# A change to a kernel

A Trainium2 kernel in Tile. Each change is traced through the code before it is run; then its result is given, and at the end why.

## The inputs

From the reference program:

~~~python
D_MODEL = 2048
BATCH = 1
SEQ = 512
DEPTH = 1
CHUNK = 64
HEAD_DIM = 128
N_HEADS_SB = 8
N_HEADS_FOX = 8
W_SB = N_HEADS_SB * HEAD_DIM
W_FOX = N_HEADS_FOX * HEAD_DIM
MIX_WIDTH = W_SB + W_FOX
IN_COLS = 3 * W_SB + 3 * W_FOX + N_HEADS_FOX
D_FF = 4 * D_MODEL
Q_BLOCK = 128
EPS = 1e-6
kernel_name = "hybrid_stickbreaking_fox_block"
_drawn_inputs = setup_inputs
def setup_inputs(seed: int = 0) -> dict:
    key = jax.random.key(seed)
    ks = jax.random.split(key, 12)
    f32 = jnp.float32
    x = jax.random.normal(ks[0], (BATCH, SEQ, D_MODEL), f32)
    g_attn = 1.0 + 0.05 * jax.random.normal(ks[1], (DEPTH, D_MODEL), f32)
    w_in = jax.random.normal(ks[2], (DEPTH, D_MODEL, IN_COLS), f32) * D_MODEL ** -0.5
    b_f = jax.random.uniform(ks[3], (DEPTH, N_HEADS_FOX), f32, 1.0, 4.0)
    g_out_sb = 1.0 + 0.05 * jax.random.normal(ks[4], (DEPTH, W_SB), f32)
    g_out_fox = 1.0 + 0.05 * jax.random.normal(ks[5], (DEPTH, W_FOX), f32)
    w_out = jax.random.normal(ks[6], (DEPTH, MIX_WIDTH, D_MODEL), f32) * MIX_WIDTH ** -0.5
    g_mlp = 1.0 + 0.05 * jax.random.normal(ks[7], (DEPTH, D_MODEL), f32)
    w_up = jax.random.normal(ks[8], (DEPTH, D_MODEL, D_FF), f32) * D_MODEL ** -0.5
    w_down = jax.random.normal(ks[9], (DEPTH, D_FF, D_MODEL), f32) * D_FF ** -0.5
    g_final = 1.0 + 0.05 * jax.random.normal(ks[10], (D_MODEL,), f32)
    return {"x": x, "g_attn": g_attn, "w_in": w_in, "b_f": b_f,
            "g_out_sb": g_out_sb, "g_out_fox": g_out_fox, "w_out": w_out,
            "g_mlp": g_mlp, "w_up": w_up, "w_down": w_down, "g_final": g_final}
def setup_inputs(seed=0):
    import zlib
    import numpy as np
    out = dict(_drawn_inputs(seed))
    spreads = {}
    factors = {}
    for name, (base, spread) in spreads.items():
        noise = np.random.default_rng([zlib.crc32(name.encode()), seed]).standard_normal(out[name].shape)
        drawn = base * np.exp(spread * noise) if base else spread * noise
        out[name] = __import__('jax').numpy.asarray(drawn.astype(out[name].dtype))
    for name, factor in factors.items():
        out[name] = (out[name] * factor).astype(out[name].dtype)
    return out
~~~

## The kernel

This version passes the check below. Parts that the changes do not touch are left out, as marked.

~~~python
from contextlib import ExitStack
import concourse.bass as bass
import concourse.tile as tile
from concourse import mybir
from concourse._compat import with_exitstack
from concourse.masks import make_identity
F32 = mybir.dt.float32
F32R = mybir.dt.float32r
AF = mybir.ActivationFunctionType
ALU = mybir.AluOpType
PSUM = bass.MemoryType.PSUM
P = 128
NT = 512
TB = NT // P
D = 2048
KC = D // P
NH = 8
# ... lines 18 to 21 left out
WSB = NH * P
O1 = 6 * WSB
NU = DFF // P // 2
NV = 3 * P
# ... lines 26 to 28 left out
def block_kernel(ctx, tc, x, g_attn, w_in, b_f, g_out_sb, g_out_fox, w_out, g_mlp, w_up, w_down, g_final, y):
    nc = tc.nc
    pe, act, dve, pool, sp = nc.tensor, nc.scalar, nc.vector, nc.gpsimd, nc.sync
    x = x[0]
    y = y[0]
    w_in, w_out, w_up, w_down = w_in[0], w_out[0], w_up[0], w_down[0]
    cp = ctx.enter_context(tc.tile_pool(name="const", bufs=1))
    wp = ctx.enter_context(tc.tile_pool(name="w", bufs=3))
# ... lines 37 to 41 left out
    lows, last_heads = [None], [None] * 5
    def split(hi, lo, src, scale=None):
        if scale is None:
            ins = act.copy(hi, src)
            lows[0] = dve.tensor_tensor(lo, src, hi.bitcast(F32), op=ALU.subtract)
        else:
            ins = act.mul(hi, src, scale)
# ... lines 49 to 51 left out
    def hi_lo(n):
# ... lines 53 to 56 left out
        return [wp.tile([P, 2 * NT], F32R, tag=f"w{c}", name=f"w{c}")[:, :n] for c in "hl"]
# ... lines 58 to 61 left out
    def rsqrt(out, v, a, b):
        act.activation(a, v, AF.Ln)
        act.activation(a, a, AF.Exp, scale=-0.5)
        dve.scalar_tensor_tensor(b, a, -0.5, v, op0=ALU.mult, op1=ALU.mult)
        dve.tensor_tensor(b, b, a, op=ALU.mult)
        dve.scalar_tensor_tensor(out, b, 1.5, a, op0=ALU.add, op1=ALU.mult)
    def row_rstd(ss, name):
        v = cp.tile([P, TB], F32, name=name + "v")
        dve.tensor_reduce(v, ss, axis=mybir.AxisListType.X, op=ALU.add)
        dve.tensor_scalar(v, v, 1.0 / D, EPS, op0=ALU.mult, op1=ALU.add)
# ... lines 72 to 101 left out
    form1 = ctx.enter_context(tc.tile_pool(name="form1", bufs=1, reuse_waits="tile"))
    h4 = [[form1.tile([P, 4, NT], F32R, tag=EARLY[2 * i + j], name=f"h{c}{i}") for j, c in enumerate("HL")] for i in range(KC // 4)]
# ... lines 104 to 107 left out
    K8 = KC // 2
    def v_columns(h):
        return 2 * WSB + h * P if h < NH else o0 + 2 * WSB + (h - NH) * P
    class Plan:
        def __init__(self):
            self.jobs = []
        def at(self, t, f, *args):
            self.jobs.append((t, len(self.jobs), f, args))
        def run(self):
            for _, _, f, args in sorted(self.jobs, key=lambda j: j[:2]):
                f(*args)
    class Piece:
        def __init__(self, src, a, b):
            self.src, self.a, self.b = src, a, b
        def load(self):
            self.raw = wp.tile([P, self.a, self.b], F32, tag="wraw", name="wraw")
            sp.dma_start(self.raw, self.src)
        def source(self):
            return self.raw
        def cast(self):
            self.hi, self.lo = (w.rearrange("p (a b) -> p a b", a=self.a) for w in hi_lo(self.a * self.b))
            act.copy(self.hi, self.source())
        def low(self):
            lows[0] = dve.tensor_tensor(self.lo, self.source(), self.hi.bitcast(F32), op=ALU.subtract)
        def plan(self, plan, load, cast, low):
            plan.at(load, self.load)
            plan.at(cast, self.cast)
            plan.at(low, self.low)
            return self
    def q_piece(i, which, half):
        h = order[i]
        c0 = (o0 if h >= NH else 0) + h % NH * P + which * WSB
        return Piece(w_in[half * K8 * P:(half + 1) * K8 * P, c0:c0 + P].rearrange("(a p) c -> p a c", p=P), K8, P)
    manual = tc.manual_schedule(engines={pe.engine, act.engine, dve.engine, sp.engine})
    manual.__enter__()
    acc_cms = [tc.tile_pool(name="acca", bufs=2, space=PSUM, reuse_waits="tile")]
    accs = [acc_cms[0].__enter__()]
    acc_turn = [0]
    class acc:
        @staticmethod
        def tile(*args, **kwargs):
            acc_turn[0] += 1
            return accs[1 - acc_turn[0] % 2].tile(*args, **kwargs)
    ps_of = {}
    def project(i, which, piece, half, k0, k1):
        if half == 0 and k0 == 0:
            ps_of[i, which] = acc.tile([P, NT], F32, tag="acc", name="accq")
        for a in range(k0, k1):
            k = half * K8 + a
            mm3(ps_of[i, which], piece.hi[:, a, :], piece.lo[:, a, :], hH[k], hL[k], k == 0, k == KC - 1)
    gp_cm = tc.tile_pool(name="gp", bufs=1, reuse_waits="tile")
# ... lines 159 to 164 stand in the diff
        vq = [stage.enter_context(tc.tile_pool(name="vq0", bufs=1, side="right", reuse_waits="tile"))]
        vps = [stage.enter_context(tc.tile_pool(name=f"v{c}", bufs=1, space=PSUM, reuse_waits="tile")) for c in "xyz"]
        HALVES = slice(0, 4), slice(4, 8)
        x1 = vf.tile([P, 2, K8, 2 * P], F32, tag="e0", name="x1")
        x11, x21 = x1[:, 0], x1[:, 1]
        x12, f5 = (vf.tile([P, K8, 2 * P], F32, tag=f"e{i}", name=name) for i, name in ((1, "x12"), (2, "f5")))
        def bank(c):
            return vps["xyz".index(c)].tile([P, 2, NT], F32, tag=c, name=f"v{c}")
        def vtile(i):
            return vq[min(i, 1)].tile([P, K8, NV], F32, tag=f"q{i}", name=f"q{i}")
        def stored(i):
            return vq[0].tile([P, 2, NV], F32, tag=f"s{i}", name=f"s{i}")
        vrows = w_in.rearrange("(s a p) c -> s p a c", s=2, p=P)
# ... lines 178 to 180 left out
        plan = Plan()
# ... lines 182 to 184 left out
        def load_x(k, n):
            i = k % 4
            sp.dma_start(x_block(k)[:, :, i * P:(i + n) * P], xq[:, :, k * P:(k + n) * P])
# ... lines 188 to 198 left out
        def x_low(k):
            dve.scalar_tensor_tensor(hL[k], turned[k], g_in[:, k:k + 1], hH[k].bitcast(F32), op0=ALU.mult, op1=ALU.subtract)
        def x_more(k):
            dve.tensor_scalar(x1[:, :, k, :], turned[k].rearrange("p (s n) -> p s n", s=2), g_in[:, k:k + 1], None, op0=ALU.mult)
        def x_right(k):
            act.mul(x12[:, k - K8, :], turned[k][:, :2 * P], g_in[:, k:k + 1])
        def x_sum(k):
            dve.scalar_tensor_tensor(f5[:, k - K8, :], turned[k][:, 2 * P:], g_in[:, k:k + 1], x21[:, k - K8, :], op0=ALU.mult, op1=ALU.add)
# ... lines 207 to 211 left out
        w_rows = w_in.rearrange("(s a p) c -> a p s c", s=2, p=P)
        c0, m = v_columns(order[0]), 2 * P + NH
        w_of = {}
        idle_ps = bank("x")
        still = wp.tile([P, 2 * NT], F32R, tag="wh", name="still")[:, :2 * P]
# ... lines 217 to 220 left out
        def keep_busy(n):
            for _ in range(n):
                pe.matmul(idle_ps[:, 0, :2 * P], still[:, :P], still, start=True, stop=True)
        def first_part(j, piece, i, part):
            for t in range(TB):
                ts = slice(t * P, (t + 1) * P)
                a, b = (hH[j], piece.hi) if part == "hh" else (hH[j], piece.lo) if part == "hl" else (hL[j], piece.hi)
                pe.matmul(first_ps[t][:, :m], a[:, ts], b[:, i, :], start=j == 0 and part == "hh", stop=False, skip_group_check=True)
        def first_values(j, piece, i, half):
            for t in (2 * half, 2 * half + 1):
# ... lines 231 to 253 stand in the diff
                 9: ((-2.59, turn_x), (-1.9, "cast"), (-1.85, x_high), (-1.6, x_right), (-1.5, "low"), (-1.4, x_low), (-1.3, x_sum))}
        for j, jobs in early.items():
            for dt, f in jobs:
                if isinstance(f, str):
                    plan.at(mm_at[j] + dt, getattr(pieces[j][0], f))
                else:
                    plan.at(mm_at[j] + dt, f, j)
        for k in range(2, K8):
            t, j = mm_at[k], k + K8
            for jj, dt in ((k, 0.0), (j, step)):
                for half in range(2):
                    plan.at(t + dt + 0.74 * half, first_values, jj, *pieces[jj], half)
            w = pieces[k][0]
            cast, low = (-2.4, -1.4) if k == 2 else (-5.36, -3.91)
# ... lines 268 to 275 stand in the diff
        plan.at(-55, columns, g_in, g_rows, KC)
        for i in range(TB + 1):
            plan.at(mm_at[2 + i] + 0.8, square_x, i // TB, i % TB, idle_ps)
        quads = {1: {}, 2: {}}
        early_11 = []
        def load_rows_of(t_, group, name, a, b=None):
            s, j = int(name[0]) - 1, int(name[1]) - 1
            c0 = v_columns(order[2 if group == 1 else 8]) + j * NV
            b = a if b is None else b
            sp.dma_start(t_[:, b:b + 2], vrows[s][:, a:a + 2, c0:c0 + NV])
        def load_quadrant(group, name, i, rows=range(0, K8, 2)):
# ... lines 287 to 290 left out
        def load_early():
            for half in range(2):
                early_11.append(vf.tile([P, 4, NV], F32, tag=f"e{5 + half}", name="early"))
# ... lines 294 to 297 left out
        TV = mm_at[KC - 1] + step - 0.2
        rows_ = xr.tile([KC + 2 * NH, P], F32, name="rows")
        def load_rows():
            i = 0
            for r in (g[0].rearrange("(h p) -> h p", p=P) for g in (g_mlp, g_out_sb, g_out_fox)):
                sp.dma_start(rows_[i:i + r.shape[0], :], r)
                i += r.shape[0]
            sp.dma_start(bf, b_f.to_broadcast([P, NH]))
        def take_rows():
            columns(g_rest, rows_, KC + 2 * NH)
            dve.tensor_scalar(g_rest[:, KC:], g_rest[:, KC:], -0.5 / P, None, op0=ALU.mult)
        plan.at(mm_at[5] + 0.5, load_rows)
        plan.at(TV + 3.05, take_rows)
        def sums_of_x(p, a):
            out, u, v = {7: (x21, x11, x21), 6: (x11, f5, x11)}[p]
            dve.tensor_tensor(out[:, a], u[:, a], v[:, a], op=ALU.subtract)
# ... lines 314 to 320 left out
        def copy_first(i, ps):
            if i == 0:
                first_v[0] = wp.tile([P, TB, 2 * P], F32, tag="wraw", name="v0")
            act.copy(first_v[0][:, 2 * i:2 * i + 2], ps[:, :, :2 * P])
            act.copy(gates[:, 2 * i:2 * i + 2], ps[:, :, 2 * P:m])
            if i == 1:
                sp.dma_start(vd[0], first_v[0])
        plan.at(TV + 5.1, copy_first, 0, Y)
        plan.at(TV + 7.8, copy_first, 1, Z)
        class Product(Piece):
            def __init__(self, p, group, a, T, first):
                self.p, self.a0, self.T, self.group = p, a, T, group
                self.a, self.b, self.first = 2, NV, first
                self.names = {1: ("11",), 2: ("21",), 3: ("22",), 5: ("11", "12", "11"), 6: ("11", "22", "11"),
                              4: ("21", "21", "11"), 7: ("12", "22", "12")}[p]
# ... lines 336 to 339 left out
            def sum(self):
                out, u, v = (quads[self.group][n][:, self.a0:self.a0 + 4] for n in self.names)
                dve.tensor_tensor(out, u, v, op=ALU.subtract)
            def left(self, k):
                p = self.p
                if p in (1, 2, 4):
                    i, j = {1: (0, 0), 2: (1, 0), 4: (1, 1)}[p]
                    return [h[k + i * K8][:, j * 2 * P:(j + 1) * 2 * P] for h in (hH, hL)]
                return [h[:, k, :] for h in S[p]]
            def multiply(self):
                ps = self.T[0]
                for t in range(2):
                    ts = slice(t * P, (t + 1) * P)
                    for i in range(2):
                        k = self.a0 + i
                        lh, ll = self.left(k)
                        mm3(ps[:, t, :NV], lh[:, ts], ll[:, ts], self.hi[:, i, :], self.lo[:, i, :],
                            self.first and k == 0, k == K8 - 1)
# ... lines 358 to 362 left out
        STARTS[2] = {p: END + i * TP for i, p in enumerate((2, 1, 5, 6, 4, 7, 3))}
# ... lines 364 to 487 left out
        def third():
            return wp.tile([P, 2, NV], F32, tag="wraw", name="s2")
        def open_quads():
            xr_cm.__exit__(None, None, None)
            vq.append(stage.enter_context(tc.tile_pool(name="vq1", bufs=1, side="right", reuse_waits="tile")))
# ... lines 493 to 497 left out
        for group in (1, 2):
# ... lines 499 to 501 left out
            T = {c: [None] for c in "xyz"}
# ... lines 503 to 522 left out
        for piece, load, cast, low in zip(first_pieces, (5.9, 6.0, END + 6 * TP), (21.1, 35.0, END + 7 * TP - 3.5), (22.55, 37.15, END + 7 * TP - 1.5)):
# ... lines 524 to 534 left out
    acc_cms.append(tc.tile_pool(name="accb", bufs=2, space=PSUM, reuse_waits="tile"))
# ... lines 536 to 541 left out
    with tc.tile_pool(name="att", bufs=1, side="right", reuse_waits="tile") as at, \
            tc.tile_pool(name="attp", bufs=1, space=PSUM, reuse_waits="tile") as atp:
# ... lines 544 to 549 left out
        plan = Plan()
# ... lines 551 to 601 left out
        class Head:
            def __init__(self, i):
                self.i, self.h = i, order[i]
# ... lines 605 to 632 left out
            def plan_fox(self, plan, t):
                h = self.h - NH
                def load():
                    self.cb = at.tile([P, NT], F32, tag="ul5", name="cb")
                    sp.dma_start(self.cb, ckd[h:h + 1, :].to_broadcast([P, NT]))
# ... lines 638 to 651 left out
                def scale():
                    dve.reciprocal(self.l, self.l)
                    for i, r in enumerate(rows(self.w)):
                        dve.tensor_scalar(r, r, self.l[:, i:i + 1], None, op0=ALU.mult)
                for dt, f in ((-4.0, load), (10.85, start), (14.6, maxed), (16.8, soft), (20.1, scale)):
# ... lines 657 to 671 left out
            def p_low(self):
                dve.tensor_tensor(self.pl, self.pt[:, :1280], self.ph.bitcast(F32), op=ALU.subtract)
# ... lines 674 to 700 left out
            def square_low(self):
                dve.tensor_tensor(self.sl, self.sq, self.sh.bitcast(F32), op=ALU.subtract)
# ... lines 703 to 710 left out
            def norm_2(self):
                gv = g_sb[:, self.h:self.h + 1] if self.h < NH else g_fx[:, self.h - NH:self.h - NH + 1]
                sq, va, ra = self.sq, self.va, self.ra
                dve.scalar_tensor_tensor(sq, self.q, P * EPS, ra, op0=ALU.add, op1=ALU.mult)
                dve.tensor_tensor(sq, sq, ra, op=ALU.mult)
                dve.scalar_tensor_tensor(va, sq, -3.0 * P, ra, op0=ALU.add, op1=ALU.mult)
                dve.scalar_tensor_tensor(mixed[:, self.h, :], self.os, gv, va, op0=ALU.mult, op1=ALU.mult)
        class WeightSums:
            def __init__(self, m, ds, place):
                self.m, self.ds, self.place, self.n = m, ds, place, len(ds) * NT
            def load(self, sides=(0, 1)):
                if 0 in sides:
                    self.b = self.place()
                    self.q = [self.b[:, i] for i in range(4)]
                for s in sides:
                    src = w_out[(2 * self.m + s) * P:(2 * self.m + s + 1) * P].rearrange("p (j c) -> p j c", j=2)
                    sp.dma_start(self.b[:, 2 * s:2 * s + 2], src[:, :, self.ds[0] * NT:self.ds[0] * NT + self.n])
            def high(self, i):
                self.both = at.tile([P, 2, NT], F32R, tag="thi", name="tboth")
                act.copy(self.both[:, 0], self.q[(0, 2)[i]][:, :NT])
            def low(self, i):
                dve.tensor_tensor(self.both[:, 1], self.q[(0, 2)[i]][:, :NT], self.both[:, 0].bitcast(F32), op=ALU.subtract)
                sp.dma_start(wraws[i][:, self.m // 2, :, self.m % 2], self.both.bitcast(F32))
            def sum(self, i):
                out, u, v = ((0, 1, 0), (1, 3, 1), (3, 3, 0), (2, 2, 3))[i]
                dve.tensor_tensor(self.q[out], self.q[u], self.q[v], op=ALU.subtract)
            def high_6(self):
                self.hi = at.tile([P, 2, NT], F32R, tag="thi", name="thi")[:, 0]
                act.copy(self.hi, self.q[3][:, :NT])
            def low_6(self):
                t2 = self.q[3][:, :NT]
                dve.tensor_tensor(t2.bitcast(F32R), t2, self.hi.bitcast(F32), op=ALU.subtract)
                sp.dma_start(whigh[:, self.m // 2, self.m % 2], self.hi.bitcast(F32))
            def store(self, q0=0, q1=4):
                sp.dma_start(wsums[:, self.m // 2, q0:q1, self.ds[0]:self.ds[0] + len(self.ds), self.m % 2],
                             self.b[:, q0:q1].rearrange("p q (d c) -> p q d c", c=NT))
# ... lines 747 to 769 stand in the diff
                at_ = (23.7, 24.4, 25.1, TPER + 2.4) if n > 8 else [TPER + dt for dt in (2.4, 3.1, 6.4, 7.1)]
                jobs += [(dt, lambda j=j: w.sum(j)) for j, dt in enumerate(at_)] + [(at_[-1] + 0.1, w.store)]
            for dt, f in jobs:
                plan.at(t + dt, f)
        def last_values(pieces, step, t):
            if step == 0 and t == 0:
                banks = [accs[1].tile([P, NT], F32, tag="acc", name="accv") for _ in range(2)]
                now["v"] = [banks[t_ // 2][:, t_ % 2 * 2 * P:(t_ % 2 + 1) * 2 * P] for t_ in range(TB)]
            ts = slice(t * P, (t + 1) * P)
            for i in range(4):
                k = 4 * step + i
                mm3(now["v"][t], hH[k][:, ts], hL[k][:, ts], pieces[step].hi[:, i, :], pieces[step].lo[:, i, :],
                    k == 0 and t % 2 == 0, k == KC - 1)
        def take_last_values():
# ... lines 784 to 786 left out
            last_heads[2] = lows[0]
        TRI, TPER = 0.681, 27.05
        heads = [Head(i) for i in range(2 * NH)]
        T0 = 0.0
        begin_ = [T0 - 21.8] + [T0 + 0.0 + TPER * n for n in range(2 * NH)]
        for n in range(2 * NH + 1):
            t = TPER * n
            i_s, i_o = n - 1, n - 2
            if n < 2 * NH:
                pieces = []
                for a, (which, hf) in enumerate(((0, 0), (0, 1), (1, 0), (1, 1))):
                    if n == 0 and a < 3:
# ... lines 799 to 809 stand in the diff
                    marks = [(2, 0, 2, 16.2), (2, 2, 8, 17.6), (3, 0, 4, 21.6), (3, 4, 8, 24.3)]
                for a, k0, k1, dt in marks:
                    plan.at(t + dt, project, n, (0, 0, 1, 1)[a], pieces[a], a % 2, k0, k1)
                for which, dt in ((0, 21.4 if n else 19.0), (1, TPER + 0.3)):
                    plan.at(t + dt, scale_u, n, which)
                    plan.at(t + dt + 0.75, high_u, n, which)
                    plan.at(t + dt + 1.45, low_u, n, which)
            else:
                pieces = []
                for a in range(4):
                    c = v_columns(order[2 * NH - 2])
                    k0 = 4 * a
                    w = Piece(w_in[k0 * P:(k0 + 4) * P, c:c + 2 * P].rearrange("(a p) c -> p a c", p=P), 4, 2 * P)
                    cast, low = ((-11.7, -6.9), (0.3, 3.3), (9.0, 10.0), (13.0, 14.5))[a]
                    pieces.append(w.plan(plan, t + cast - 16, t + cast, t + low))
                unit = 0
                for a in range(4):
                    for tt in range(TB):
                        dt = 1.45 * unit + (0 if unit < 2 else 1.95) + (0 if unit < 13 else 1.1)
                        plan.at(t + dt, last_values, pieces, a, tt)
                        unit += 1
# ... lines 831 to 864 left out
        for m in range(4):
            whole(m, TPER * 2 * m)
# ... lines 867 to 876 left out
    form2 = ctx.enter_context(tc.tile_pool(name="form2", bufs=1, reuse_waits="tile"))
    class form:
        @staticmethod
        def tile(*args, tag, **kwargs):
            return (form1 if tag in EARLY else form2).tile(*args, tag=tag, **kwargs)
    G_ORDER = (1, 2, 6, 5, 7, 3, 4)
    G = {p: [form.tile([P, NH, 2 * P], F32R, tag=ROOMS[2 * i + c], name=f"g{p}") for c in range(2)]
         for i, p in enumerate(G_ORDER)}
# ... lines 885 to 890 left out
    PAIRS = (0, 1, 4, 5, 6, 7, 2, 3)
    sm = ctx.enter_context(tc.tile_pool(name="sm", bufs=2, reuse_waits="tile"))
    xp_cm = tc.tile_pool(name="xp", bufs=1, reuse_waits="tile")
    xp = xp_cm.__enter__()
    ops, turns = ExitStack(), ExitStack()
    trp = turns.enter_context(tc.tile_pool(name="tr1", bufs=2, space=PSUM, side="right", reuse_waits="tile"))
    xd = [dp.tile([P, TB, NT], F32, name=f"xd{n}") for n in range(4)]
    def a_source(p, c, s=None):
# ... lines 899 to 902 left out
        if p == 6:
            dve.tensor_tensor(s, s, a11, op=ALU.subtract)
        if p == 7:
            dve.tensor_tensor(a21, a11, a21, op=ALU.subtract)
        if p == 3:
            dve.tensor_tensor(a12, a12, s, op=ALU.subtract)
# ... lines 909 to 911 left out
    class Unit:
        def __init__(self, u):
            self.u = u
            cols = slice(2 * u * P, 2 * (u + 1) * P)
            rows_ = w_up.rearrange("(a i p) f -> i p a f", i=2, p=P)
            self.rows = rows_[0][:, :, cols], rows_[1][:, :, cols]
            self.b = []
            if u >= 2:
                self.load(0)
# ... lines 921 to 940 stand in the diff
            return [w.rearrange("p (a b) -> p a b", b=P) for w in hi_lo(2 * NT)]
        def parts(self, p):
            src = self.source(p)
            hi, lo = self.room(p)
            split(hi, lo, src)
            return hi, lo
        def multiply(self, p, parts):
            hi, lo = parts
# ... lines 949 to 954 left out
            if self.both:
                narrow_first = p in (2, 3, 4)
                for narrow in (narrow_first, not narrow_first):
                    for a in PAIRS:
                        last = a == PAIRS[-1] and narrow != narrow_first
                        if narrow:
                            ins = pe.matmul(ps[:, 2 * P:], lo[:, a, :], f_parts(p, a)[0], start=False, stop=last, skip_group_check=True)
                        else:
                            ins = pe.matmul(ps, hi[:, a, :], f_both(p, a), start=a == PAIRS[0] and p in (1, 5), stop=last, skip_group_check=True)
                return ins
            if p == 2:
                pe.matmul(self.rest, hi[:, 0, :], f_parts(p, PAIRS[0])[0], start=True, stop=True, skip_group_check=True)
            for a in PAIRS:
                ins = mm3(ps, hi[:, a, :], lo[:, a, :], *f_parts(p, a), a == PAIRS[0] and p in (1, 5), a == PAIRS[-1])
            return ins
        def product(self, p):
            ins = self.multiply(p, self.parts(p))
            self.finish(p)
            return ins
# ... lines 974 to 1003 left out
        def finish(self, p):
            if self.both:
                self.copies(p)
                self.sums(p)
                if p == 3:
                    for _ in self.squares():
# ... lines 1010 to 1034 left out
    aps, bps, cps = (ops.enter_context(tc.tile_pool(name=f"{c}ps", bufs=1, space=PSUM, reuse_waits="tile")) for c in "abc")
# ... lines 1036 to 1047 left out
    def out_piece(p, db, m0):
# ... lines 1049 to 1054 left out
        else:
            raw = out_weights(p, db, m0)
# ... lines 1057 to 1065 left out
    def out_weights(p, db, m0):
        raw = wp.tile([P, 2, NT], F32, tag="wraw", name="wo")
        cols = slice(db * NT, (db + 1) * NT)
# ... lines 1069 to 1074 left out
    units, casts = [], [None]
    first_loads = [(u, k, slice(a, a + 2)) for u in range(2) for k in range(2) for a in range(0, KC // 2, 2)]
    hr, quarter = [[None, None], [None, None]], {}
    def begin(t, j, db):
# ... lines 1079 to 1081 left out
            quarter[t, j] = xp.tile([P, 2, NT], F32, tag="x2", name="x2", bufs=3)
# ... lines 1083 to 1104 left out
    def take_squares():
        t0, n, x_ = squares.pop(0)
# ... lines 1107 to 1113 left out
    for db in range(2):
# ... lines 1115 to 1138 left out
        for i, p in enumerate(G_ORDER):
            for m0 in (2,) if db == 0 and p in (1, 2) else (4, 6, 0, 2):
                ins = out_piece(p, db, m0)
# ... lines 1142 to 1154 left out
            if db == 0 and p == 5:
# ... lines 1156 to 1158 left out
                rw = ctx.enter_context(tc.tile_pool(name="rw", bufs=5, side="right", reuse_waits="tile"))
# ... lines 1160 to 1198 left out
    def form_steps(p, c, u):
        src = a_source(p, c)
        yield
        st = wp.tile([P, 2, 2, 2 * P], F32R, tag="wraw", name="st")
        act.copy(st[:, 0], src)
        yield
        dve.tensor_tensor(st[:, 1], src, st[:, 0].bitcast(F32), op=ALU.subtract)
        (g0, j0), (g1, j1) = (at_unit[u + i] for i in range(2))
        if g0 == g1:
            sp.dma_start(ufd[g0][p][:, :, j0:j0 + 2, :], st.bitcast(F32))
        else:
            for i, (g, j) in enumerate(((g0, j0), (g1, j1))):
                sp.dma_start(ufd[g][p][:, :, j, :], st[:, :, i, :].bitcast(F32))
    def last_steps(u, h):
        yield
        st = wp.tile([P, 2, NT], F32R, tag="wraw", name="su")
        act.copy(st[:, 0], hidden[0][:, u, h])
        yield
        dve.tensor_tensor(st[:, 1], hidden[0][:, u, h], st[:, 0].bitcast(F32), op=ALU.subtract)
        sp.dma_start(usd[u][:, :, h, :], st.bitcast(F32))
    ORDER = (1, 5, 2, 6, 3, 7, 4)
    UF_AT = dict(zip(ORDER, (1, 5, 6, 2, 7, 4, 3)))
# ... lines 1221 to 1223 left out
    def x2(t, n):
        return M[QUADS[t // 2][n // 2]][:, t % 2, n % 2, :]
    def load_uf(p, group):
        uf[p] = form.tile([P, 2, group[1], 2 * P], F32R, tag=f"fh{UF_AT[p]}", name=f"uf{p}")
        sp.dma_start(uf[p].bitcast(F32), ufd[group][p])
    def load_b(group, db):
# ... lines 1230 to 1232 left out
        for s in range(2):
            for j in range(2):
                t_ = rw.tile([P, n, NT], F32, tag="rw", name="wd")
                c0 = j * 2 * NT + db * NT
                sp.dma_start(t_, rows_[s][:, :, c0:c0 + NT])
                b.append(t_)
        return b
    def multiply_down(ps, p, u0, hi, lo, first, last):
        m = hi.shape[1]
        for t in range(2):
            ts = slice(t * P, (t + 1) * P)
            for u in range(m):
                mm3(ps[:, t, :], uf[p][:, 0, u0 + u, ts], uf[p][:, 1, u0 + u, ts], hi[:, u, :], lo[:, u, :],
                    first and u == 0, last and u == m - 1)
    def down_source(p, b, u0, m):
        b11, b12, b21, b22 = (t_[:, u0:u0 + m] for t_ in b)
        if p == 5:
            dve.tensor_tensor(b11, b12, b11, op=ALU.subtract)
        if p == 6:
            dve.tensor_tensor(b11, b22, b11, op=ALU.subtract)
        if p == 4:
            dve.tensor_tensor(b21, b21, b11, op=ALU.subtract)
        if p == 7:
            dve.tensor_tensor(b12, b22, b12, op=ALU.subtract)
        return {1: b11, 2: b21, 5: b11, 6: b11, 4: b21, 7: b12, 3: b22}[p]
    def down_take(p, db, ps, first):
        if first:
# ... lines 1260 to 1266 left out
    def second(p, b, db, n):
        src = down_source(p, b, 0, n)
        ps = M1[db] if p == 1 else dps.tile([P, 2, NT], F32, tag="dps", name="accd")
        for u0 in range(0, n, 2):
            m = min(2, n - u0)
            hi, lo = down_room(m)
            casts[0] = split(hi, lo, src[:, u0:u0 + m, :])
# ... lines 1274 to 1276 left out
    def add_residual(p, db):
        t0, j = {2: (0, 0), 3: (0, 1), 4: (1, 0), 7: (1, 1)}[p]
        r = wp.tile([P, 2, NT], F32, tag="wraw", name="xr")
        sp.dma_start(r, xd[2 * j + db][:, 2 * t0:2 * t0 + 2, :])
        yield
        for t in range(2):
            act.mul(r[:, t], r[:, t], v2[:, 2 * t0 + t:2 * t0 + t + 1])
        yield
        dve.tensor_tensor(M[p][:, :, db, :], M[p][:, :, db, :], r, op=ALU.add)
        if p == 7:
            dve.tensor_tensor(M[4][:, :, db, :], M[4][:, :, db, :], r, op=ALU.subtract)
    hidden = {}
    todo, sg = [], []
    old = None
    ins = units[0].multiply(1, begun[0])
    with tc.issue_after(ins.ins):
        turn_quarter(1, 0, 1)
    units[0].multiply(2, begun[1])
    units[0].finish(1)
# ... lines 1296 to 1301 stand in the diff
        for j in range(2):
            with tc.issue_after(ins.ins):
                ins = units[j].product(p)
            q = {5: 6, 6: 7, 7: 3}.get(p)
            if q is not None:
                with tc.issue_after(lows[0].ins):
                    if (q, j) != (6, 0):
                        left_form(q, 1, 1 - j)
# ... lines 1310 to 1313 left out
    dve.tensor_scalar(v2, v2, 1.0 / D, EPS, op0=ALU.mult, op1=ALU.add)
    ev = cp.tile([P, TB], F32, name="ev")
    dve.scalar_tensor_tensor(ev, v2, EPS, v2, op0=ALU.mult, op1=ALU.mult)
    xp_cm.__exit__(None, None, None)
    hx = ctx.enter_context(tc.tile_pool(name="hx", bufs=1, reuse_waits="tile"))
    more_parts.append(lambda: parts_at(hx, "hx"))
    sg_cm = tc.tile_pool(name="sg", bufs=1, reuse_waits="tile")
    sg.append(sg_cm.__enter__())
# ... lines 1322 to 1326 left out
    class FirstDown:
        def source(self, i):
            return b_first[0][:, 2 * i:min(2 * i + 2, GROUPS[0][1])]
        def room(self, i):
            m = min(2, GROUPS[0][1] - 2 * i)
            return [w.rearrange("p (a b) -> p a b", a=m) for w in hi_lo(m * NT)]
        def multiply(self, i, parts):
            multiply_down(M1[0], 1, 2 * i, *parts, i == 0, i == 1)
# ... lines 1335 to 1338 left out
    steps = [(u - i, p, n) for u in range(2, NU)
             for n, (i, p) in enumerate(((0, 1), (1, 4), (0, 5), (1, 3), (0, 6), (0, 2), (0, 7))) if u - i >= 2]
# ... lines 1341 to 1346 left out
        if w is not None and k not in srcs and k not in rooms:
            srcs[k] = w.source(p)
    def step_cast(k):
        w, p = at_step(k)
        if w is not None and k not in rooms:
            rooms[k] = w.room(p)
            act.copy(rooms[k][0], srcs[k])
    def step_low(k):
        w, p = at_step(k)
        if w is not None and k in srcs:
            hi, lo = rooms[k]
            lows[0] = dve.tensor_tensor(lo, srcs.pop(k), hi.bitcast(F32), op=ALU.subtract)
    going, later, pair_next = [], [], None
    def form_low():
        if going and going[0][1] == 2:
            next(going.pop()[0], None)
        if todo and not going:
            job = todo.pop(0)
            going.append([(form_steps if len(job) == 3 else last_steps)(*job), 1])
            next(going[0][0])
    with tc.manual_schedule(engines={pe.engine, act.engine, dve.engine}):
        for k in range(3):
            for step in (step_source, step_cast, step_low):
                step(k)
        step_source(3)
        for k in range(len(steps)):
# ... lines 1373 to 1392 left out
            if w is not None:
                w.sums(p)
                if p == 3:
                    later.append(w.squares())
# ... lines 1397 to 1411 left out
    M1.append(mps2.tile([P, 2, NT], F32, tag="m1", name="m1_1"))
# ... lines 1413 to 1417 left out
    def last_weights(n, at_):
        raw = rw.tile([P, 4, NT], F32, tag="rw", name="wl")
        f = 2 * (NU - 2)
        sp.dma_start(raw, w_down[f * P:(f + 4) * P, n * NT:(n + 1) * NT].rearrange("(a p) c -> p a c", p=P))
        for u in range(2):
            t_ = at_[u]([P, 2, 2, NT], f"ws{n}_{u}")
            ws[n, u] = (t_[:, 0], t_[:, 1])
            split(t_[:, 0], t_[:, 1], raw[:, 2 * u:2 * u + 2, :])
    def in_form(p):
        return lambda shape, name: form.tile(shape, F32R, tag=f"fh{UF_AT[p]}", name=name)
    def last_hidden(u, *tiles):
        us[u] = []
        for i in range(2):
            t_ = tiles[i]([P, 2, NT], f"us{u}_{i}")
            sp.dma_start(t_.bitcast(F32), usd[u][:, :, i, :])
            us[u].append((t_[:, 0], t_[:, 1]))
    todo += [(u, h) for u in range(2) for h in range(2)]
    pieces = [(p, db) for db in range(2) for p in (2, 3, 7, 4)]
    spare = None
    down = [(g, db, i, p, u0) for g, group in enumerate(GROUPS) for db in range(2) for i, p in enumerate(ORDER)
# ... lines 1438 to 1442 left out
    with tc.manual_schedule(engines={pe.engine, act.engine, dve.engine}):
        for k in range(-4, len(down)):
# ... lines 1445 to 1457 left out
            if 0 <= k + 2 < len(down):
                dve.tensor_tensor(rooms[k + 2][1], srcs.pop(k + 2), rooms[k + 2][0].bitcast(F32), op=ALU.subtract)
# ... lines 1460 to 1472 left out
            if g == 2 and spare is None:
                sg_cm.__exit__(None, None, None)
                spare = ctx.enter_context(tc.tile_pool(name="spare", bufs=1, reuse_waits="tile"))
            if g > 2 and pieces and i == 1 and u0 == 0:
                residual.append(add_residual(*pieces.pop(0)))
# ... lines 1478 to 1490 left out
    in_w = lambda shape, name: wp.tile(shape, F32R, tag="wraw", name=name)
    last_hidden(0, in_w, in_w)
    last_weights(0, [lambda shape, name, i=i: spare.tile(shape, F32R, name=name) for i in range(2)])
    for p in ORDER:
        second(p, bs[len(GROUPS) - 1, 1], 1, GROUPS[-1][1])
        if p == 6:
            first_ready = lows[0]
    last_low = lows[0]
    both = form.tile([P, 2, 2, NT], F32R, tag=f"fh{UF_AT[1]}", name="us1")
    last_hidden(1, *(lambda shape, name, i=i: both[:, i] for i in range(2)))
# ... lines 1501 to 1503 left out
    def last_product(t, n, *banks):
        ts = slice(t * P, (t + 1) * P)
        parts = [slice(0, NT)] if (t, n) != (TB - 1, 3) else [slice(0, 2 * P), slice(2 * P, NT)]
        for ps, cols in zip(banks, parts):
            for i in range(4):
                wh, wl = ws[n, i // 2]
                mul = mm3(ps[:, cols], *(h[:, ts] for h in us[i // 2][i % 2]), wh[:, i % 2, cols], wl[:, i % 2, cols],
                          i == 0, i == 3)
        order_ = ExitStack()
        for j, (ps, cols) in enumerate(zip(banks, parts)):
            x2_ = x2(t, n)[:, cols]
# ... lines 1515 to 1524 stand in the diff
    def mean_square(t, tile):
        v, c = tile, 4 if t < TB - 1 else 3
        dve.tensor_reduce(v, ss3[:, t, :c], axis=mybir.AxisListType.X, op=ALU.add)
        dve.tensor_scalar(v, v, 1.0 / D, ev[:, t:t + 1], op0=ALU.mult, op1=ALU.add)
    def last_row(t):
        v, a, b_ = (cp.tile([P, 1], F32, name=f"{c}3{t}") for c in "vab")
        if t < TB - 1:
            mean_square(t, v)
        else:
            dve.tensor_scalar(before_last, ss3[:, t, 3:4], 1.0 / D, before_last, op0=ALU.mult, op1=ALU.add)
            dve.tensor_scalar(v, last_sum, 1.0 / D, before_last, op0=ALU.mult, op1=ALU.add)
        act.activation(a, v, AF.Ln)
        act.activation(a, a, AF.Exp, scale=-0.5)
        dve.tensor_scalar(b_, a, v, a, op0=ALU.mult, op1=ALU.mult)
        dve.tensor_scalar(v, b_, -3.0, a, op0=ALU.add, op1=ALU.mult)
        rows_ = y[t * P:(t + 1) * P]
        if t < TB - 1:
            for i, q in enumerate((sp, act)):
                m = M[QUADS[t // 2][i]][:, t % 2]
                if t < 2:
                    act.mul(m, m, v)
                else:
# ... lines 1547 to 1553 stand in the diff
            act.mul(m[2][:, 2 * P:], m[2][:, 2 * P:], v)
            dve.tensor_scalar(m[2][:, :2 * P], m[2][:, :2 * P], v, None, op0=ALU.mult)
            for n, q in ((3, sp), (1, act), (0, sp), (2, act)):
                q.dma_start(rows_[:, n * NT:(n + 1) * NT], m[n])
    with tc.issue_after(first_ready.ins):
        closing(0, (2, 2, 1), (6, 6, 1))
    with tc.issue_after(last_low.ins):
        last_weights(1, [in_form(5), in_form(2)])
        closing(1, (2, 2, 1), (6, 6, 1))
        for n in (2, 3):
            closing(n - 2, (3, 3, 6), (3, 3, 5))
            last_weights(n, [in_form(6), in_form(3)] if n == 2 else [in_form(7), in_form(4)])
# ... lines 1566 to 1572 stand in the diff
    for n in range(4):
        two = two_banks(n)
        for t in range(2):
            last_product(t, n, two[:, t])
    for db in range(2):
        closing(db, (7, 7, 6), (4, 4, 7), (7, 7, 5))
    for t in range(2):
        last_row(t)
    four, mul = [], None
    for t in range(2, TB):
        for n in range(4):
            if t == 2:
                four.append(two_banks(n))
            banks = [four[n][:, t - 2]] + ([four[1][:, 0]] if (t, n) == (TB - 1, 3) else [])
            with ExitStack() as order_:
                if mul is not None:
                    order_.enter_context(tc.issue_after(mul.ins))
                mul, ins = last_product(t, n, *banks)
            if (t, n) == (TB - 1, 2):
                mean_square(t, before_last)
        with tc.issue_after(ins.ins):
# ... lines 1594 to 1596 left out
_INS = ["x", "g_attn", "w_in", "b_f", "g_out_sb", "g_out_fox", "w_out", "g_mlp", "w_up", "w_down", "g_final"]
_OUTS = [((1, 512, 2048), "float32")]
def kernel(**inputs):
# ... lines 1600 to 1606 left out
    for name in _INS:
        a = _np.ascontiguousarray(inputs[name])
        arrays[f"in_{name}_dram"] = a
        args.append(nc.dram_tensor(f"in_{name}_dram", a.shape, _mybir.dt.from_np(a.dtype), kind="ExternalInput").ap())
    for i, (shape, dtype) in enumerate(_OUTS):
        dt = _mybir.dt.from_np(_np.dtype(dtype))
        args.append(nc.dram_tensor(f"out_{i}_dram", shape, dt, kind="ExternalOutput").ap())
# ... lines 1614 to 1618 left out
~~~

## The check

Each version is built for the chip and then run in the instruction-level simulator with its race detector on. The run must end, and the outputs must be finite and agree with the reference within bounds. A version can fail by a data race, a semaphore race, a deadlock, NaN or inf, wrong values, a read of memory that it has not written, or a refusal by the build. The simulator fills memory that was never written with NaN and refuses most reads of bytes that still belong to an earlier tile. Tile gives a tile its slot at its first write; tiles of one tag take their slots in the order in which the code first writes them, while other ready work may be reordered; a deadlock over slots is found when the kernel is built.

## Change 1, to the kernel above

~~~diff
--- before.py
+++ after.py
@@ -159,6 +159,7 @@
     gp = gp_cm.__enter__()
     onesr = gp.tile([P, P], F32R, name="onesr")
     cq = gp.tile([P, TB, NH], F32, name="cq")
+    gp.tile([P, 96], F32, name="pad3")
     first_pieces = [q_piece(0, which, half) for which, half in ((0, 0), (0, 1), (1, 0))]
     with ExitStack() as stage:
         vf = stage.enter_context(tc.tile_pool(name="vf", bufs=1, reuse_waits="tile"))
@@ -231,23 +232,42 @@
                 ts = slice(t * P, (t + 1) * P)
                 mm3(first_ps[t][:, :m], hH[j][:, ts], hL[j][:, ts], piece.hi[:, i, :], piece.lo[:, i, :], j == 0, j == KC - 1)
         seq = [0, 1, K8, K8 + 1] + [j for k in range(2, K8) for j in (k, k + K8)]
-        t0, step = 6.5, 1.93
+        t0, step = 5.9, 1.93
         mm_at = {j: t0 + step * n for n, j in enumerate(seq)}
-        pieces = {}
-        for j in (0, K8, 1, K8 + 1):
-            pieces[j] = Piece(w_rows[j % K8][:, j // K8:j // K8 + 1, c0:c0 + m], 1, m), 0
+        pieces, room = {}, {}
+        class Placed(Piece):
+            def __init__(self, raw):
+                self.raw, self.a, self.b = raw, *raw.shape[1:]
+        def load_pair(raw, src):
+            sp.dma_start(raw, src)
+        early_w = [vf.tile([P, K8 * 2 * P], F32, tag=f"e{i}", name="wfirst")[:, :6 * m].rearrange("p (a b) -> p a b", b=m) for i in (3, 4)]
+        for i, j in enumerate((0, 1, K8, K8 + 1)):
+            pieces[j] = Placed(early_w[0][:, i:i + 1]), 0
         for k in range(2, K8):
-            w = Piece(w_rows[k][:, :, c0:c0 + m], 2, m)
+            if k < 6:
+                room[k] = early_w[0][:, 4:6] if k == 2 else early_w[1][:, 2 * k - 6:2 * k - 4]
+                w = Placed(room[k])
+            else:
+                w = Piece(w_rows[k][:, :, c0:c0 + m], 2, m)
             pieces[k], pieces[k + K8] = (w, 0), (w, 1)
-        begin = [(load_x, 0, 2), (pieces[0][0].load,), (pieces[1][0].load,), (load_x, 8, 2), (pieces[8][0].load,), (load_x, 2, 2),
-                 (pieces[9][0].load,), (pieces[2][0].load,), (load_x, 10, 2), (load_x, 4, 4), (pieces[3][0].load,), (load_x, 12, 4)]
+        def load_w(k):
+            if k in room:
+                load_pair(room[k], w_rows[k][:, :, c0:c0 + m])
+            else:
+                pieces[k][0].load()
+        def load_first_w(s):
+            load_pair(early_w[0][:, 2 * s:2 * s + 2],
+                      w_in[s * K8 * P:s * K8 * P + 2 * P, c0:c0 + m].rearrange("(a p) c -> p a c", p=P))
+        begin = [(load_x, 0, 1), (load_first_w, 0), (load_x, 1, 1), (load_x, 8, 2), (load_first_w, 1), (load_x, 2, 2), (load_w, 2),
+                 (load_x, 10, 2), (load_w, 3), (load_x, 4, 4), (load_w, 4), (load_x, 12, 4)]
         for i, (f, *args) in enumerate(begin):
             plan.at(-50 + i, f, *args)
         for j in seq[:4]:
             for part, wait in zip(("hh", "hl", "lh"), (0.0, 0.6, 1.1)):
                 plan.at(mm_at[j] + wait, first_part, j, *pieces[j], part)
         plan.at(-58.0, keep_busy, 9)
-        plan.at(1.6, keep_busy, 3)
+        plan.at(-54.5, keep_busy, 1)
+        plan.at(1.0, keep_busy, 5)
         early = {0: ((-5.0, turn_x), (-4.1, "cast"), (-4.0, x_high), (-3.9, "low"), (-3.5, x_low), (-3.3, x_more)),
                  1: ((-1.83, turn_x), (-1.8, "cast"), (-1.75, x_high), (-1.7, "low"), (-1.6, x_low), (-1.5, x_more)),
                  8: ((-1.16, turn_x), (-1.1, "cast"), (-1.05, x_high), (-1.0, "low"), (-0.9, x_low), (-0.5, x_sum), (-0.4, x_right)),
@@ -268,8 +288,8 @@
             jobs = [(-2.95, turn_x, k), (-2.2, x_high, k), (-1.5, x_low, k), (-0.75, x_more, k),
                     (-1.02, turn_x, j), (-0.3, x_high, j), (0.4, x_right, j), (0.85, x_low, j), (1.6, x_sum, j),
                     (cast, w.cast), (low, w.low)]
-            if k > 3:
-                jobs.append((-14.0, w.load))
+            if k > 4:
+                jobs.append((-14.0, load_w, k))
             for dt, f, *args in jobs:
                 plan.at(t + dt, f, *args)
         plan.at(-60, settle)
@@ -747,23 +767,26 @@
         def whole(m, t):
             w = WeightSums(m, (0, 1), lambda: mixed[:, :NH].rearrange("p (q a) n -> p q (a n)", a=2))
             loads, first, second = ((-15.0, 2.7), (21.5, 22.3, TPER + 3.3), (TPER + 1.75, TPER + 2.5, TPER + 6.7)) if m else \
-                ((20.5, 20.6), (TPER + 1.75, TPER + 2.5, TPER + 3.3), (TPER + 5.8, TPER + 6.6, TPER + 7.3))
+                ((20.5, 20.6), (TPER + 1.75, TPER + 2.5, TPER + 4.5), (TPER + 10.0, TPER + 10.7, TPER + 13.0))
             for i in range(2):
                 plan.at(t + loads[i], w.load, (i,))
             for i, at_ in enumerate((first, second)):
                 for dt, f in zip(at_, (w.high, w.low, w.sum)):
                     plan.at(t + dt, f, i)
-            for dt, f in ((second[2] + 0.1, lambda: w.store(0, 2)), (TPER + 9.2, lambda: w.sum(2)), (TPER + 17.5, lambda: w.sum(3)),
+            for dt, f in ((second[2] + 0.1, lambda: w.store(0, 2)), (TPER + (9.2 if m else 17.0), lambda: w.sum(2)), (TPER + (17.5 if m else 21.0), lambda: w.sum(3)),
                           (2 * TPER + 1.75, w.high_6), (2 * TPER + 2.5, w.low_6), (2 * TPER + 2.6, lambda: w.store(2, 4))):
                 plan.at(t + dt, f)
         def half(m, d, n):
             t = TPER * n
             w = WeightSums(m, (d,), lambda: at.tile([P, 2, 1280], F32, tag="ws", name="ws")
                            .rearrange("p a b -> p (a b)")[:, :4 * NT].rearrange("p (q n) -> p q n", q=4))
-            jobs = [(17.6 if n == 8 else 8.3, w.load)]
+            def load():
+                with tc.issue_after(lows[0].ins):
+                    w.load()
+            jobs = [(17.6 if n == 8 else 8.3, load if n == 7 else w.load)]
             if d == 0:
                 c, a = (23.2, (1.75, 2.4, 3.1, 3.8, 5.6, 6.4)) if n > 7 else (16.4, (5.5, 6.3, 7.0, 9.0, 12.0, 17.4))
-                jobs += [(c, lambda: w.high(0)), (c + 0.7, lambda: w.low(0)), (c + 1.2, lambda: w.sum(0)), (c + 2.0, lambda: w.sum(1))]
+                jobs += [(c, lambda: w.high(0)), (c + 0.7, lambda: w.low(0)), (c + 1.2, lambda: w.sum(0)), (c + 2.0 if n > 7 else TPER + 3.5, lambda: w.sum(1))]
                 jobs += [(TPER + dt, f) for dt, f in zip(a, (lambda: w.high(1), lambda: w.low(1), lambda: w.sum(2), lambda: w.sum(3), w.high_6, w.low_6))]
                 jobs += [(TPER + a[-1] + 0.1, w.store)]
             else:
@@ -799,11 +822,12 @@
                         pieces.append(first_pieces[a])
                         continue
                     cast, low = ((-11.7, -6.9), (0.3, 5.4), (5.6, 10.9), (12.45, 13.95))[a]
-                    if n == 1 and a == 0:
-                        cast, low = -7.0, -5.0
+                    load = cast - 16 if n != 2 or a else -21.4
+                    if n == 1:
+                        load = -23.0 if a == 0 else load
+                        cast, low = ((-7.0, -5.0), (-3.0, -2.0), (2.9, 3.9), (8.5, 9.5))[a]
                     if n == 0:
-                        cast, low = 16.3, 18.2
-                    load = cast - 16 if n != 2 or a else -21.4
+                        cast, low, load = 16.3, 18.2, 0.3
                     pieces.append(q_piece(n, which, hf).plan(plan, t + load, t + cast, t + low))
                 marks = [(0, 0, 1, 0.0), (0, 1, 6, 2.6), (0, 6, 8, 8.4), (1, 0, 8, 9.75), (2, 0, 8, 15.2), (3, 0, 4, 20.6), (3, 4, 8, 24.4)]
                 if n == 0:
@@ -921,20 +945,29 @@
                 self.load(1)
             self.A = None
             self.both = u >= 2
+            self.summed = False
         def load(self, i, a=slice(0, KC // 2)):
             if a.start == 0:
                 self.raw = rw.tile([P, KC // 2, 2 * P], F32, tag="rw", name="wu")
                 self.b.append([self.raw[:, :, j * P:(j + 1) * P] for j in range(2)])
             sp.dma_start(self.raw[:, a], self.rows[i][:, a])
+        def sums_ahead(self):
+            (b11, b12), (b21, b22) = self.b
+            dve.tensor_tensor(b11, b12, b11, op=ALU.subtract)
+            dve.tensor_tensor(b12, b22, b12, op=ALU.subtract)
+            self.summed = True
         def source(self, p):
             (b11, b12), (b21, b22) = self.b
-            if p == 5:
+            if p == 5 and not self.summed:
                 dve.tensor_tensor(b11, b12, b11, op=ALU.subtract)
             if p == 6:
                 dve.tensor_tensor(b11, b22, b11, op=ALU.subtract)
             if p == 4:
-                dve.tensor_tensor(b21, b21, b11, op=ALU.subtract)
-            if p == 7:
+                with ExitStack() as order_:
+                    if self.summed:
+                        order_.enter_context(tc.issue_after(lows[0].ins))
+                    dve.tensor_tensor(b21, b21, b11, op=ALU.subtract)
+            if p == 7 and not self.summed:
                 dve.tensor_tensor(b12, b22, b12, op=ALU.subtract)
             return {1: b11, 2: b21, 5: b11, 6: b11, 4: b21, 7: b12, 3: b22}[p]
         def room(self, p):
@@ -1296,6 +1329,8 @@
     units[0].finish(2)
     for p in (1, 2):
         ins = units[1].product(p)
+    for unit in units[:2]:
+        unit.sums_ahead()
     left_form(4, 1, 0)
     left_form(5, 1, 0)
     for p in (5, 6, 7, 4, 3):
@@ -1515,10 +1550,12 @@
             ins = dve.tensor_tensor(x2_, x2_, ps[:, cols], op=ALU.add)
             junk = spare.tile([P, NT], F32, tag="junk", name="junk3")
             act.activation(junk[:, cols], x2_, AF.Square, accum_out=last_sum if j else ss3[:, t, n:n + 1])
-            if len(parts) == 1:
+            if (t, n) == (TB - 1, 2):
+                dve.tensor_tensor(last_pieces[0], x2_, gf[:, n * NT:(n + 1) * NT], op=ALU.mult)
+            elif len(parts) == 1:
                 pool.tensor_tensor(x2_, x2_, gf[:, n * NT:(n + 1) * NT], op=ALU.mult)
             else:
-                scaled = dve.tensor_tensor(last_piece[:, cols], x2_, gf[:, n * NT:(n + 1) * NT][:, cols], op=ALU.mult)
+                scaled = dve.tensor_tensor(last_pieces[1][:, cols], x2_, gf[:, n * NT:(n + 1) * NT][:, cols], op=ALU.mult)
                 order_.enter_context(tc.issue_after(scaled.ins))
         order_.close()
         return mul, ins
@@ -1547,7 +1584,7 @@
                     dve.tensor_scalar(m, m, v, None, op0=ALU.mult)
                 q.dma_start(rows_[:, i * 2 * NT:(i + 1) * 2 * NT].rearrange("p (a b) -> p a b", a=2), m)
         else:
-            m = [x2(t, 0), x2(t, 1), x2(t, 2), last_piece]
+            m = [x2(t, 0), x2(t, 1), *last_pieces]
             act.mul(m[1], m[1], v)
             dve.tensor_scalar(m[3], m[3], v, None, op0=ALU.mult)
             dve.tensor_scalar(m[0], m[0], v, None, op0=ALU.mult)
@@ -1566,7 +1603,7 @@
     gf = form.tile([P, D], F32, tag="fl3", name="gf")
     sp.dma_start(gf, g_final.unsqueeze(0).to_broadcast([P, D]))
     act.mul(gf, gf, -0.5)
-    last_piece = spare.tile([P, NT], F32, name="last")
+    last_pieces = [spare.tile([P, NT], F32, name="last") for _ in range(2)]
     homes = [(mps, "m1"), (mps2, "m1"), (dps, "dps"), (dps, "dps")]
     def two_banks(i):
         return homes[i][0].tile([P, 2, NT], F32, tag=homes[i][1], name="acce")
~~~

### Trace

1. The hunks in order.
 - `gp` (bufs=1): `pad3`, 384 bytes a partition, no later mention in the printed lines.
 - First stage: `Placed`, `load_pair`, `load_w`, `load_first_w`; two tiles of `vf`, tags `e3` and `e4`; a new `begin` list; new `keep_busy` times on `idle_ps`.
 - The loop over k: loads by `load_w`, for k > 4 only.
 - `whole`: later times for m == 0 on `mixed[:, :NH]`.
 - `half`: `load` inside `issue_after` for n == 7, and a later `sum(1)` for n <= 7.
 - Weight pieces of head 1: new cast and low times on tags `wraw`, `wh`, `wl`.
 - `Unit`: `sums_ahead`, the flag `summed`, and an `issue_after` at p == 4. Both calls stand after products 1 and 2 of unit 1.
 - `last_product` and `last_row`: `last_pieces[0]` for column block 2 of the last row, `last_pieces[1]` for block 3.
 - `last_piece` becomes a list of two tiles of `spare` (bufs=1), both with `name="last"`.

2. First weights: do the new slices cover what is read? m = 264, so `[:, :6 * m]` is 1584 of the 2048 floats. `early_w[0]` has rows 0 to 5, with 0 to 3 going to pieces 0, 1, 8, 9. `load_first_w(0)` reads w_in rows 0 to 255 into rows 0 and 1, and `load_first_w(1)` reads rows 1024 to 1279 into 2 and 3. This matches `enumerate((0, 1, K8, K8 + 1))`. Piece 2 takes rows 4:6. `early_w[1]` gives k = 3 rows 0:2, k = 4 rows 2:4, k = 5 rows 4:6. `begin` loads 2, 3, 4; the loop loads 5, 6, 7. `Placed` sets `raw`, `a`, `b`, which `cast` and `low` use. x loads: 0, 1, 8-9, 2-3, 10-11, 4-7, 12-15, so all sixteen. Every byte read has a load first. Other users of `e3` and `e4` stand in omitted lines.

3. `pad3` is neither written nor read in the printed lines, so no access can go wrong through it. `keep_busy` rewrites `idle_ps` with start=True from `still`; its writer `settle` is at -60, before -58 and -54.5.

4. `whole`: does a delayed read of m = 0 meet the load of m = 1? Both use `mixed[:, :NH]`, with q0 and q1 loaded by side 0. With TPER = 27.05, `whole(1, 54.1)` plans `w.load, (0,)` at 54.1 - 15.0 = 39.1. For m = 0, `sum(1)` is now at 27.05 + 13.0 = 40.05, `store(0, 2)` at 40.15 and `sum(2)` at 44.05. Before, they stood at 34.35, 34.45 and 36.25, all ahead of 39.1. `Plan.run` sorts by time, so the load of m = 1 is traced first and overwrites q0 and q1. `sum(1)` computes q1 = q3 - q1 with a foreign q1, the store writes m = 1's raw q0 as m = 0's sum, and `sum(2)` takes the foreign q0. Dependencies follow program order, so nothing repairs this. If the kernel runs, these `wsums` values are wrong.

5. The other pairs: m = 1 has `sum(2)` at 54.1 + 27.05 + 9.2 = 90.35 and m = 2 loads side 0 at 93.2, in the right order. For side 1, m = 0 stores q2 and q3 at 56.7 and m = 1 loads them at 56.8. Only the m = 0 to m = 1 pair is hit.

6. `half`: `sum(1)` for n <= 7 is at TPER + 3.5, after `sum(0)` and before `high(1)` at TPER + 5.5. q1 and q3 are untouched between them, and `sum(2)`, which changes q3, comes at TPER + 7.0. The order holds. The `issue_after` block traces sp DMAs, while `lows[0]` is on the vector engine, so it can at most be without effect.

7. Head 1: can the three slots of `wh` close a loop? Casts are at 20.05, 24.05, 29.95 and 35.55. The cast at 35.55 reuses the slot of head 1's piece 0, whose last products are planned at 27.05 + 8.4 = 35.45. The cast at 29.95 reuses head 0's piece 3, last read by a project at 24.3. Each reader is earlier in the plan. `wraw` loads at 0.3, 4.05, 11.35, 16.65: the fourth waits for the low at 18.2, which depends on none of it. No loop.

8. `sums_ahead`: b11 = b12 - b11 first, then b12 = b22 - b12. This keeps the raw b12 for the first. Products 1 and 2 of both units precede it in the text. Then p = 6 uses b22 - b11, p = 7 uses b12 already summed, p = 4 uses b21 - b11, p = 3 uses b22. The values equal the old ones. For p = 4 the edge goes to an earlier vector instruction, so it points backward in the text.

9. `last_pieces`: do the two tiles have two slots? The list calls `spare.tile([P, NT], F32, name="last")` twice with no tag. `spare` has bufs=1, and an untagged tile goes by its name. The rest of the code fits this: tiles live together without a tag have separate names, as in `name=f"{c}3{t}"` and `ws{n}_{u}`. So both tiles share the one slot of "last", and the second's first write waits for the first's release.

10. The first write of tile 0 is at (t, n) = (3, 2): `dve.tensor_tensor(last_pieces[0], ...)`. Its last readers are in `last_row(3)`: the two multiplies by `v` on `m[2]`, and the DMA of `m[2]`. Release comes after that DMA.

11. The first write of tile 1 is at (3, 3), j = 0: `scaled = dve.tensor_tensor(last_pieces[1][:, cols], ...)`. Can the scheduler run ahead of it and release tile 0? `order_.enter_context(tc.issue_after(scaled.ins))` puts the j = 1 vector add behind `scaled`. That add feeds the Square whose `accum_out` is `last_sum`. `last_row(3)` computes `v` from `last_sum`, and `m[2]` is multiplied by `v`. So `scaled` waits for tile 0's release, the release for the DMA, the DMA for `v`, `v` for `last_sum`, `last_sum` for the j = 1 add, and that add for `scaled`. This is a closed cycle that reordering cannot open.

12. Operands there: the new vector multiply at (3, 2) reads two SBUF float32 tensors and writes SBUF, which is legal. Block 2 is left unscaled in `x2_`, and `last_row` takes `last_pieces[0]` for it. Apart from the slot, the data flow is sound.

13. Ranking: the slot cycle of step 11 holds on every schedule and is found when the kernel is built. The overwritten sums of step 4 are also certain, but show only in a run. The cycle is met first. The remaining doubt is whether equal names share a slot; if they did not, wrong values would follow. The forecast is a deadlock over the slot of "last".

Verdict before the run: it deadlocks (chance of passing: 3 in 100).

### Result

The version deadlocked.

~~~text
DeadlockException: Deadlock detected!
Tile last_17024 (needed by I-17347, InstTensorTensor from kernel.py::1558) is waiting for a slot of tag 'last' (without tag= or offset=, a tile's tag is its name) of pool 'spare' (bufs=1); all of that tag's slots are held by last_17023.
If the tiles on a line above must be live at the same time, raise bufs= for their tag or give some of them another tag.
  line 1651, in kernel: with _tile.TileContext(nc, schedule_with_timeline_sim=True) as tc:
~~~

## Trying a fix

Step 9, with the cycle of step 11: `last_17024`, needed by I-17347, waits for tag 'last' of 'spare' (bufs=1), held by `last_17023`. Two names supply two slots. Step 4's overwrite needs m = 1's side-0 load after `sum(2)` at 44.05; moving that load keeps the new times.

~~~diff
--- before.py
+++ after.py
@@ -767,5 +767,5 @@
         def whole(m, t):
             w = WeightSums(m, (0, 1), lambda: mixed[:, :NH].rearrange("p (q a) n -> p q (a n)", a=2))
-            loads, first, second = ((-15.0, 2.7), (21.5, 22.3, TPER + 3.3), (TPER + 1.75, TPER + 2.5, TPER + 6.7)) if m else \
+            loads, first, second = ((-9.9 if m == 1 else -15.0, 2.7), (21.5, 22.3, TPER + 3.3), (TPER + 1.75, TPER + 2.5, TPER + 6.7)) if m else \
                 ((20.5, 20.6), (TPER + 1.75, TPER + 2.5, TPER + 4.5), (TPER + 10.0, TPER + 10.7, TPER + 13.0))
             for i in range(2):
@@ -1604,5 +1604,5 @@
     sp.dma_start(gf, g_final.unsqueeze(0).to_broadcast([P, D]))
     act.mul(gf, gf, -0.5)
-    last_pieces = [spare.tile([P, NT], F32, name="last") for _ in range(2)]
+    last_pieces = [spare.tile([P, NT], F32, name=f"last{i}") for i in range(2)]
     homes = [(mps, "m1"), (mps2, "m1"), (dps, "dps"), (dps, "dps")]
     def two_banks(i):
~~~

With tags `last0` and `last1` neither piece waits for the other, so the cycle opens. The load of m = 1 moves from 39.1 to 44.2, behind `sum(2)` and well before its first use at 75.6. The second slot costs 2048 bytes a partition in `spare`, whose room is not printed; that and faults in omitted lines are the remaining risk. A pass is likely. Chance of passing: 80 in 100.

The patched version was refused by the build.

~~~text
ValueError: Not enough space for pool "spare" with 22 kb per partition, max_allocated=0 in MemoryType.SB. There was 20 kb per partition left
  Pool allocated at kernel.py:1510
  line 1652, in kernel: block_kernel(tc, *args)
~~~

### A second try, on top of the first

The run shows that the first patch fell short: its second slot has no room, and the build stops before it can judge the cycle. The message asks for 22 kb in "spare" with 20 kb left. The printed tiles give that sum: `ws0_0` and `ws0_1` are [P, 2, 2, NT], 8 kb each, and `junk`, `last0`, `last1` take 2 kb each. The line that names two tiles adds the last 2 kb. A repair that keeps both pieces live in `spare` has to supply two slots within 20 kb. `ws[0, 0]` is last read by the products of (3, 0), and piece 0 is first written at (3, 2), so it can take tag `ws0_0`; piece 1 keeps tag `last`. No other pool has to grow. The moved load of m = 1 stays.

~~~diff
--- before.py
+++ after.py
@@ -1604,5 +1604,5 @@
     sp.dma_start(gf, g_final.unsqueeze(0).to_broadcast([P, D]))
     act.mul(gf, gf, -0.5)
-    last_pieces = [spare.tile([P, NT], F32, name=f"last{i}") for i in range(2)]
+    last_pieces = [spare.tile([P, NT], F32, tag=tag, name="last") for tag in ("ws0_0", "last")]
     homes = [(mps, "m1"), (mps2, "m1"), (dps, "dps"), (dps, "dps")]
     def two_banks(i):
~~~

The pool is back at 8 + 8 + 2 + 2 = 20 kb, the size with which the deadlocked version was placed. Piece 0 now waits only for the matmuls of column block 0, all earlier in the text and independent of `v`, so no cycle remains. The new risk is a reader of `ws[0, 0]` in omitted lines, or a numeric fault not yet reached by any run. Both look small. Chance of passing: 86 in 100.

The patched version passed the check.

The build no longer reports the cycle, and all outputs agree in the simulator; the patched version was not run on a chip. The patch cures the slot fault, since piece 0 gets bytes that `ws[0, 0]` has released. For piece 0 it costs no order: the `issue_after(mul.ins)` of the last loop already puts the products of (3, 2), which the write of piece 0 needs, behind those of (3, 0). It gives up lead time for m = 1's load. Tag `ws0_1` is also last read by the products of (3, 0) and could serve as well. No run had the slot repair without the load's move, so the need for that move rests on the plan times of step 4 and not on a run.

## Why change 1 failed

The rule that decides the case is one slot per tag times `bufs`, with the name as the tag where none is given; it comes from the message and the code. With `bufs=1`, a second tile of that tag can be written only after the first one's release, so that release must not depend on the write.

Before the change there was one `last_piece`, and block 2 was scaled in place in `x2_`.

On a chip. The build stops while the instructions are being ordered, so no program exists and nothing reaches a chip.

The trace in hindsight. The forecast was right. Steps 9 to 11 decided it and hold. The result settles the doubt of step 13, whether equal names share a slot.

Step 4's overwrite was never reached by a run of the failing version: the build stopped first. The patched version does not have that order, as its load of m = 1 stands at 44.2, after `sum(2)` at 44.05.

Step 3 on `settle`, step 7 on other `wh` users and step 8 on the first products of unit 0 rest partly on left-out lines.

To carry over. When a change turns one untagged tile into several made with the same name, count them against the `bufs` of their tag, then check whether the first one's release depends on the second one's first write. Before adding a slot, add up the pool's bytes.
